# A change to a kernel

A Trainium2 kernel in raw Bass. Each change is traced through the code before it is run; then its result is given, and at the end why.

## The inputs

From the reference program:

~~~python
D_MODEL = 1024
BATCH = 1
SEQ = 1024
DEPTH = 1
HEAD_DIM_A = 128
KV_HEADS_A = 4
DILATED_GROUPS = ((128, 1), (512, 4), (2048, 16))
N_GROUPS_A = len(DILATED_GROUPS)
Q_HEADS_A = KV_HEADS_A * N_GROUPS_A
ROPE_THETA = 10000.0
GLA_HEADS = 4
GLA_DK = D_MODEL // 2 // GLA_HEADS
GLA_DV = D_MODEL // GLA_HEADS
GLA_LOWRANK = 16
GLA_GATE_TEMP = 16.0
GLA_CHUNK = 64
D_FF = -(-8 * D_MODEL // (3 * 256)) * 256
EPS = 1e-6
W_QA = Q_HEADS_A * HEAD_DIM_A
W_KA = KV_HEADS_A * HEAD_DIM_A
W_VA = KV_HEADS_A * HEAD_DIM_A
W_QB = GLA_HEADS * GLA_DK
W_KB = GLA_HEADS * GLA_DK
W_VB = GLA_HEADS * GLA_DV
W_RB = GLA_HEADS * GLA_DV
IN_SPLITS = (W_QA, W_KA, W_VA, W_QB, W_KB, W_VB, W_RB, GLA_LOWRANK, D_MODEL, D_MODEL)
D_IN = sum(IN_SPLITS)
D_OUT_A = W_VA
D_OUT_B = W_VB
kernel_name = "hybrid_dilated_attn_gla_swiglu"
_drawn_inputs = setup_inputs
def setup_inputs(seed: int = 0) -> dict:
    key = jax.random.key(seed)
    ks = jax.random.split(key, 20)
    f32 = jnp.float32
    def nrm(k, shape, scale):
        return jax.random.normal(k, shape, f32) * scale
    L = DEPTH
    return {
        "x": jax.random.normal(ks[0], (BATCH, SEQ, D_MODEL), f32),
        "positions": jax.random.randint(ks[1], (BATCH, 1), 0, 4096, dtype=jnp.int32)
                     + jnp.arange(SEQ, dtype=jnp.int32)[None, :],
        "norm1": 1.0 + nrm(ks[2], (L, D_MODEL), 0.05),
        "w_in": nrm(ks[3], (L, D_MODEL, D_IN), D_MODEL ** -0.5),
        "qn_a": 1.0 + nrm(ks[4], (L, HEAD_DIM_A), 0.05),
        "kn_a": 1.0 + nrm(ks[5], (L, HEAD_DIM_A), 0.05),
        "w_a_up": nrm(ks[6], (L, GLA_LOWRANK, W_KB), GLA_LOWRANK ** -0.5),
        "b_a": nrm(ks[7], (L, W_KB), 0.1),
        "gn_b": 1.0 + nrm(ks[8], (L, GLA_DV), 0.05),
        "w_proj_a": nrm(ks[9], (L, D_OUT_A, D_MODEL), D_OUT_A ** -0.5),
        "w_proj_b": nrm(ks[10], (L, D_OUT_B, D_MODEL), D_OUT_B ** -0.5),
        "w_out": nrm(ks[11], (L, D_MODEL, D_MODEL), 0.5 * D_MODEL ** -0.5),
        "norm2": 1.0 + nrm(ks[12], (L, D_MODEL), 0.05),
        "w_ffn_gate": nrm(ks[13], (L, D_MODEL, D_FF), D_MODEL ** -0.5),
        "w_ffn_up": nrm(ks[14], (L, D_MODEL, D_FF), D_MODEL ** -0.5),
        "w_ffn_down": nrm(ks[15], (L, D_FF, D_MODEL), 0.5 * D_FF ** -0.5),
    }
def setup_inputs(seed=0):
    import zlib
    import numpy as np
    out = dict(_drawn_inputs(seed))
    spreads = {}
    factors = {'norm1': 3.051,
     'qn_a': 8.0,
     'kn_a': 8.0,
     'w_a_up': 3.306,
     'b_a': 7.563,
     'gn_b': 7.083,
     'norm2': 2.828}
    for name, (base, spread) in spreads.items():
        noise = np.random.default_rng([zlib.crc32(name.encode()), seed]).standard_normal(out[name].shape)
        drawn = base * np.exp(spread * noise) if base else spread * noise
        out[name] = __import__('jax').numpy.asarray(drawn.astype(out[name].dtype))
    for name, factor in factors.items():
        out[name] = (out[name] * factor).astype(out[name].dtype)
    return out
~~~

## The kernel

This version passes the check below. Parts that the changes do not touch are left out, as marked.

~~~python
from contextlib import ExitStack
import concourse.bass as bass
from concourse import mybir
F32 = mybir.dt.float32
F32R = mybir.dt.float32r
I32 = mybir.dt.int32
ALU = mybir.AluOpType
ACT = mybir.ActivationFunctionType
AX = mybir.AxisListType
P = 128
HALF = 512
NEG = -1.0e30
# ... lines 13 to 18 left out
def decoder_layer(nc, x_d, pos_d, norm1_d, w_in_d, qn_d, kn_d, w_up_d, b_a_d, gn_d, w_pa_d, w_pb_d,
                  w_out_d, norm2_d, w_fg_d, w_fu_d, w_fd_d, inv_freq_d, out_d):
    S, D = x_d.shape[1], x_d.shape[2]
    NT = S // P
    NK = D // P
# ... lines 24 to 27 left out
    DV = gn_d.shape[1]
# ... lines 29 to 39 left out
    TEMP = 16.0
# ... lines 41 to 78 left out
    ident = sb("ident", [P, P])
# ... lines 80 to 82 left out
    act_hi = sb("act_hi", [P, NK, S], F32R)
    act_lo = sb("act_lo", [P, NK, S], F32R)
    sb("w_ring", [P, 3, 3, 1024])
    sb("rest_of_front", [P, 6 * 256])
    gain1, gain2 = small[:, 0:8], small[:, 8:16]
# ... lines 88 to 132 left out
    KB = 256
# ... lines 134 to 168 left out
    with ExitStack() as mem:
# ... lines 170 to 179 left out
        ab_raw = sb("ab_raw", [P, NK, LR])
        ab_w = sb("ab_w", [P, NK, 2 * LR], F32R)
# ... lines 182 to 184 left out
    xin = at(337 * KB // 2, "xin", [P, NT, D])
    xk = at(100 * KB, "xk", [P, NT, D])
# ... lines 187 to 189 left out
    wout = at(2 * NK * S + 9 * S + 2 * S // 4 + S + to_tail + 4 * S, "wout", [P, 4, 2, 1024], F32R)
# ... lines 191 to 199 left out
    with ExitStack() as mem:
# ... lines 201 to 203 left out
        wr = sb("wr", [P, 2, NK, 2 * P])
# ... lines 205 to 208 left out
        ps = sb("ps", [P, 2, 2, HALF])
# ... lines 210 to 222 left out
    def cav(j, lo, kts):
        return ca[:, j, lo, kts, :] if j < 6 else ca6[:, lo, kts, :]
    bank = [ctx.enter_context(nc.psum_tensor(f"bank{i}", [P, HALF], F32)) for i in range(5)]
    lvl_ps = ctx.enter_context(nc.psum_tensor("lvl_ps", [P, 2, HALF], F32))
    bank7 = ctx.enter_context(nc.psum_tensor("bank7", [P, HALF], F32))
    banks = [*(b[:, :] for b in bank), lvl_ps[:, 0, :], lvl_ps[:, 1, :], bank7[:, :]]
# ... lines 229 to 236 left out
    x_in = [sem(f"x_in{i}") for i in range(NT)]
    gain_in, pos_in, const_in = sem("gain_in"), sem("pos_in"), sem("const_in")
# ... lines 239 to 243 left out
    ssq_done, var_done, rstd_done, xn_done = sem("ssq_done"), sem("var_done"), sem("rstd_done"), sem("xn_done")
    nt_ready, nt_hi, nt_lo = sem("nt_ready"), sem("nt_hi"), sem("nt_lo")
# ... lines 246 to 248 left out
    st_ready, st_evac = sem("st_ready"), sem("st_evac")
# ... lines 250 to 291 left out
    J0 = 16 * (NC_IT - 2)
    def mix_banks(it, f, xh):
        if (it, f) == (0, 1):
            return 5 + xh, (4, 7)[xh]
        b = 4 if (it, f) == (NC_IT - 1, 0) else 0
        return b + xh, b + 2 + xh
    def turn_banks(tt):
# ... lines 299 to 305 stand in the diff
    ST0 = 7 * NPAIR + 2
    YM0 = 3 * NF_IT
    block = ctx.enter_context(nc.Block())
    def enter_phase(eng, k):
        eng.wait_ge(phase_end, 4 * k)
    def alone(eng):
        eng.sem_inc(passed, 1)
# ... lines 313 to 345 left out
    QK = [((0, 1), 0, 2), ((0, 1), 2, 2), ((2,), 0, 4), ((3,), 0, 4), ((4,), 0, 4), ((5,), 0, 4),
# ... lines 347 to 352 left out
    def table(t, j, halves):
        tiles, n = QK[j][0], QK[j][2]
        if len(tiles) == 2:
            return t[:, tiles[0]:tiles[0] + 2, None, :].broadcast_to([P, 2, n * halves, 64])
        return t[:, tiles[0]:tiles[0] + 1, :].broadcast_to([P, n * halves, 64])
    JOBS_B = {0: ["z0"], 1: ["z1"], 4: ["l0"], 5: ["l1"], 6: ["l2"], 7: ["l3"],
              8: ["m0", "l4"], 9: ["t0", "m1", "l5"], 10: ["t1", "m2", "l6"], 11: ["t2", "m3", "l7"]}
    HI_B = {0: [2], 1: [3], 2: [4], 4: [5, 6], 5: [7]}
    TAIL_B = {0: ["t3", "m4"], 1: ["t4", "m5"], 2: ["t5", "m6"], 3: ["t6", "m7"], 4: ["t7"]}
    def jobs_b(s, h, tail):
        own = [(j[0], int(j[1:]), h) for j in JOBS_B.get(s, [])]
        old = [(j[0], int(j[1:]), h - 1) for j in TAIL_B.get(s, [])] if tail else []
        return old + own if s == 4 else own + old
# ... lines 366 to 373 stand in the diff
        u = 2 * b + i
        g, n = u // 8, u % 8
        return g, n, (g == 0 and n > 0) or (g == 1 and n % 2 == 1)
    def tokens(t, g, n):
        if g == 0:
            return t[:, P * n:P * n + P]
# ... lines 380 to 412 left out
    SETS = (XS, XS, YS, XS, YS, XS, XS)
    def t_slot(n):
        return 4 + (n + 3) % 4
    @block.sync
    def _(sp):
        def load_v(i):
            sp.dma_start(w_raw[:, i, :].rearrange("p (kt n) -> p kt n", n=P),
# ... lines 420 to 430 stand in the diff
            if len(src.shape) == 3:
                dst = dst.rearrange("p (kt n) -> p kt n", n=P)
            sp.dma_start(dst, src).then_inc(raw_in[slot_of(k)], 16)
        def free(n):
            sp.wait_ge(lo_done, n - 2)
            alone(sp)
# ... lines 437 to 453 left out
        for xh in range(2):
# ... lines 455 to 486 left out
        def load_m(n):
# ... lines 488 to 493 left out
            cols = slice(2 * P * i + P * (k // 2), 2 * P * i + P * (k // 2) + P)
# ... lines 495 to 531 left out
        for tt in range(4):
            store_x2(tt)
        sp.wait_ge(x2_out[0], 16 * 4)
        sp.wait_ge(xn_done, 8 + 4)
        load_wr(0, 0)
        load_wr(0, 1)
        for tt in range(4, NT):
# ... lines 539 to 611 left out
    def _(pool):
        pool.dma_start(gain1, norm1_d[0].rearrange("(kt p) -> p kt", p=P),
                       allow_slow_non_contiguous=True).then_inc(gain_in, 16)
        pool.memset(ident[:, :], 0.0).then_inc(pool_const, 1)
# ... lines 616 to 622 left out
        def norm_rstd(j, size):
            for i in range(NT // size):
                cols = slice(size * i, size * i + size)
                pool.wait_ge(var_done, NT * j + size * i + size)
# ... lines 627 to 695 left out
        def pool_head(h, tail):
            def pool_d(p):
                for lv in range(8):
# ... lines 699 to 708 left out
                    if lv < 7:
# ... lines 710 to 712 left out
                        pool.tensor_tensor(dv[:, :, 0, :], ref, bv[:, :, 0, :], ALU.subtract).then_inc(d_done, 1)
                        pool.tensor_tensor(dv[:, :, 1, :], bv[:, :, 1, :], ref, ALU.subtract).then_inc(d_done, 1)
                    else:
# ... lines 716 to 718 left out
                        pool.tensor_tensor(dv, ref, bv, ALU.subtract).then_inc(d_done, 2)
# ... lines 720 to 724 left out
            for w in work:
# ... lines 726 to 731 left out
                elif w[0] == "S":
# ... lines 733 to 763 left out
        for tt in range(NT):
# ... lines 765 to 770 left out
        def t_add(p, e, j):
# ... lines 772 to 775 left out
            pool.tensor_tensor(t[j], x, y, ALU.subtract).then_inc(t_done, 1)
# ... lines 777 to 785 left out
        def y_mult(i, k):
            pool.wait_ge(evac, first_evac(1, k + 3) if isinstance(i, int) and i == 0 else 5 * (2 * i + 1) + 2 + k)
            pool.wait_ge(gs_done, 3 * i + k)
            pool.tensor_tensor(yq(k), yq(k), sg[:, k, :], ALU.mult).then_inc(ym_done, 1)
        def y_sums(i):
# ... lines 791 to 796 left out
            pool.tensor_tensor(sq[:, 3, :], a11, a21, ALU.subtract).then_inc(sum_pool, 1)
            pool.wait_ge(sum_pool, SP0 + 4 * i + 1)
            pool.tensor_tensor(sq[:, 1, :], sq[:, 0, :], a11, ALU.subtract).then_inc(sum_pool, 1)
            pool.wait_ge(sum_pool, SP0 + 4 * i + 3)
            pool.tensor_tensor(sq[:, 2, :], a12, sq[:, 1, :], ALU.subtract).then_inc(sum_pool, 1)
# ... lines 802 to 840 left out
    def _(act):
        def hi_tile(k, turn, width=1024):
            act.wait_ge(raw_in[slot_of(k)], 16 * turn)
            act.copy(w_hi[:, slot_of(k), 0:width], w_raw[:, slot_of(k), 0:width]).then_inc(hi_done, 1)
        def hi_a(slot, turn):
            act.wait_ge(raw_in[slot], 16 * turn)
            act.copy(w_hi[:, slot, :], w_raw[:, slot, :]).then_inc(hi_done, 1)
        def square(tt):
            act.wait_ge(x_in[tt], 16)
            if tt:
# ... lines 851 to 860 stand in the diff
            act.wait_ge(st_ready, j + 1)
            if j >= 2:
                act.wait_ge(gate_out[j % 2], 16 * (j // 2))
            act.copy(gbuf[:, j % 2, :], banks[j % 3]).then_inc(st_evac, 1)
            act.wait_ge(st_evac, j + 1)
            rows = P * tiles[0]
            if len(tiles) == 2:
                act.dma_start(v_d[rows:rows + 2 * P, P * c0:P * c0 + 2 * P].rearrange("(t p) c -> p t c", p=P),
                              gbuf[:, j % 2, :].rearrange("p (t c) -> p t c", t=2)).then_inc(gate_out[j % 2], 16)
# ... lines 870 to 900 stand in the diff
        act.wait_ge(pos_step, 16)
        act.activation(cos_t[:, :, :], trb[:, :, :], ACT.Sin).then_inc(sin_done, 1)
        act.preload_act_table_set("natural_log_exp_and_others")
        leave_phase(act)
        v_out(6)
        hi_a(0, 2)
        hi_a(1, 2)
        v_out(7)
        enter_phase(act, 1)
        def act_weights(h):
            for g in range(NG):
                act.wait_ge(c_diff, 3 * h + g + 1)
                act.activation(e8[:, g, :], e8[:, g, :], ACT.Exp, scale=SCALE).then_inc(c_exp, 1)
        def act_head_a(h, behind):
            base = 2 * TV + 16 * h
            act.wait_ge(st_ready, base)
            hi_a(2, 2 * h + 2)
            hi_a(3, 2 * h + 2)
            for s in range(16):
                act.wait_ge(st_ready, base + s + 1)
# ... lines 921 to 932 left out
                if s < 8:
                    for k in HI_A.get(s, []):
                        hi_a(k % 4, 2 * h + k // 4 + 2)
                if 2 <= s < 10:
                    j = s - 2
                    tiles, c0, n = QK[j]
                    act.wait_ge(t2_ready, 8 * h + j + 1)
                    act.wait_ge(s_ready, NB * h)
                    dst = qk_t[:, c0:c0 + n, P * tiles[0]:P * tiles[0] + P * len(tiles)]
                    if len(tiles) == 2:
# ... lines 943 to 946 left out
                for j in UNITS_AT.get(s, []):
# ... lines 948 to 959 left out
                for j in EXP_AT.get(s, []):
                    if j < NB:
                        act.wait_ge(neg_max, NB * h + j + 1)
                        for i in range(2):
# ... lines 964 to 967 left out
                            act.activation(t, t, ACT.Exp, bias=nmax[:, u:u + 1], scale=SCALE,
                                           accum_out=stats[:, NU + u:NU + u + 1]).then_inc(p_done, 1)
                if s >= 8:
                    for k in HI_A.get(s, []):
# ... lines 972 to 979 left out
        act.wait_ge(gate_out[0], 16 * (2 * NK + 4))
        act.wait_ge(gate_out[1], 16 * (2 * NK + 4))
        leave_phase(act)
        enter_phase(act, 2)
        def act_head(h, tail):
# ... lines 985 to 989 left out
            def act_z(xh):
# ... lines 991 to 996 left out
                act.activation(za[:, :], za[:, :], ACT.Exp, scale=-1.0).then_inc(z_ln, 1)
                act.wait_ge(z_ln, 2 * n + 1)
                act.activation(za[:, :], za[:, :], ACT.Ln, bias=1.0).then_inc(z_ln, 1)
            def act_e(p):
                for lv in range(8):
                    act.wait_ge(d_done, 64 * h + 16 * p + 2 * lv + 2)
                    t = dbuf[:, lv, :]
                    act.activation(t, t, ACT.Exp, scale=1.0 / TEMP).then_inc(e_done, 1)
# ... lines 1005 to 1007 left out
                act.activation(t, bcum[:, 2 * P * p:2 * P * p + 2 * P], ACT.Exp,
                               scale=1.0 / TEMP).then_inc(e_done, 1)
                if tail:
                    act.wait_ge(state_done, 8 * (h - 1) + 2 * p + 2)
                act.activation(elast[:, 2 * p:2 * p + 2], bcum[:, 2 * P * p + P - 1:2 * P * p + 2 * P:P],
                               ACT.Exp, scale=1.0 / TEMP).then_inc(el_done, 1)
            for s in range(2 * TB):
                k, xh = s // 2, s % 2
                if xh == 0:
                    act.wait_ge(st_ready, base + 2 * k)
                    for n in HI_B.get(k, []):
                        hi_tile(n, RB0 + 2 * h + n // 3 + 1)
                act.wait_ge(st_ready, base + s + 1)
# ... lines 1021 to 1070 left out
        def act_normed(h, j, ps):
            act.wait_ge(o_rstd, 8 * h + j + 1)
            act.wait_ge(obt_ready, 8 * h + (j - 1 if j >= 2 else 0))
            act.activation(obn[:, j % 2, :], ps[:, 0:DV], ACT.Copy,
                           scale=ost[:, 2, j:j + 1]).then_inc(obn_done, 1)
# ... lines 1076 to 1083 left out
        def split_hi(i):
# ... lines 1085 to 1088 left out
            if i == H:
                act.wait_ge(st_ready, 2 * B0 + 2 * TB * H)
# ... lines 1091 to 1149 left out
        def turned(tt):
            cols = slice(P * (tt % 4), P * (tt % 4) + P)
            for kh, b in enumerate(turn_banks(tt)):
                f = ((f11, f12), (f21, f22))[tt // 4][kh]
                act.wait_ge(nt_ready, F0 + 2 * tt + kh + 1)
                act.copy(f[:, :, cols], banks[b].rearrange("p (kt n) -> p kt n", n=P)).then_inc(nt_hi, 1)
        def a_tile_hi(tt):
            cols = slice(P * tt, P * tt + P)
            act.wait_ge(nt_hi, F0 + 2 * tt + 2)
# ... lines 1159 to 1193 left out
        for tt in range(4):
# ... lines 1195 to 1211 left out
        act.wait_ge(ssq_done, 2 * NT)
# ... lines 1213 to 1234 left out
        for tt in range(2):
# ... lines 1236 to 1322 left out
    def _(dve):
        def lo_tile(n, k, width=1024):
            dve.wait_ge(hi_done, n + 1)
            dve.tensor_tensor(w_lo[:, slot_of(k), 0:width], w_raw[:, slot_of(k), 0:width],
                              w_hi[:, slot_of(k), 0:width].bitcast(F32), ALU.subtract).then_inc(lo_done, 1)
        def lo_a(n, slot):
            dve.wait_ge(hi_done, n + 1)
            dve.tensor_tensor(w_lo[:, slot, :], w_raw[:, slot, :], w_hi[:, slot, :].bitcast(F32),
                              ALU.subtract).then_inc(lo_done, 1)
        def variance(j, size, i):
            cols = slice(size * i, size * i + size)
            dve.wait_ge(ssq_done, NT * j + size * i + size)
            dve.tensor_scalar(var[:, cols], ssq[:, cols], 1.0 / D, EPS, ALU.mult, ALU.add).then_inc(var_done, size)
# ... lines 1336 to 1365 stand in the diff
            steps[0] += 1
            ins.then_inc(pos_step, 1)
            dve.wait_ge(pos_step, steps[0])
        step(dve.tensor_copy(posf[:, :], posi[:, :]))
        step(dve.tensor_tensor(ang[:, :, :], posf[:, :, None].broadcast_to([P, NT, 64]),
                               invf[:, None, :].broadcast_to([P, NT, 64]), ALU.mult))
        for shift, t in ((0.0, tra), (0.25, trb)):
            tt_ = t[:, :, :]
            step(dve.tensor_scalar(tt_, ang[:, :, :], 1.0 / TWO_PI, shift, ALU.mult, ALU.add))
            step(dve.tensor_scalar(tt_, tt_, ROUND, -ROUND, ALU.add, ALU.add))
            r1 = red[:, :, :]
            step(dve.scalar_tensor_tensor(out=r1, in0=tt_, scalar=-PI_C1, in1=ang[:, :, :],
                                          op0=ALU.mult, op1=ALU.add))
            step(dve.scalar_tensor_tensor(out=r1, in0=tt_, scalar=-PI_C2, in1=r1, op0=ALU.mult, op1=ALU.add))
            step(dve.scalar_tensor_tensor(out=r1, in0=tt_, scalar=-PI_C3, in1=r1, op0=ALU.mult, op1=ALU.add))
# ... lines 1381 to 1385 left out
        dve.tensor_scalar(parf[:, :], parj[:, :], NEG, None, ALU.mult).then_inc(par_done, 1)
# ... lines 1387 to 1405 left out
        def merge_diffs(h):
# ... lines 1407 to 1412 left out
            for g in range(NG):
                dve.tensor_tensor(like(e8[:, g, :], g), order(st8[:, 0, g, :], g), like(mm8, g),
                                  ALU.subtract).then_inc(c_diff, 1)
        def merge_norm(h):
            for g in range(NG):
                dve.wait_ge(c_exp, 3 * h + g + 1)
                merge_step(dve.tensor_tensor(like(z8[:, g, :], g), order(st8[:, 1, g, :], g), like(e8[:, g, :], g),
                                             ALU.mult), 8 * h + 4 + g)
# ... lines 1421 to 1423 left out
            for g in range(NG):
                dve.tensor_tensor(e8[:, g, :], e8[:, g, :], z8[:, NG, :], ALU.mult).then_inc(c_wgt, 1)
        def merge_mul(h, g):
# ... lines 1427 to 1437 left out
            dve.tensor_tensor(w_, w_, u_, ALU.mult).then_inc(wb_mul, 1)
        def dve_head_a(h, behind):
            def rope(j):
# ... lines 1441 to 1448 left out
                dve.tensor_tensor(out, src, table(cos_t, j, 2), ALU.mult).then_inc(t1_cos, 1)
                half = rs[:, :, :].rearrange("p (t m) (a f) -> p t (m a) f", t=2, a=2) if len(QK[j][0]) == 2 else \
                    rs[:, :, :].rearrange("p m (a f) -> p (m a) f", a=2)
                dve.tensor_tensor(half, src, table(sin_t, j, 2), ALU.mult).then_inc(t1_cos, 1)
                dve.wait_ge(t1_cos, 2 * n + 2)
                dve.tensor_tensor(r[:, :, 0:64], r[:, :, 0:64], rs[:, :, 64:128], ALU.subtract).then_inc(rot_done, 1)
                dve.tensor_tensor(r[:, :, 64:128], r[:, :, 64:128], rs[:, :, 0:64], ALU.add).then_inc(rot_done, 1)
            def qk_norm(j):
                n = 8 * h + j
                tiles, c0, size = QK[j]
                dve.wait_ge(t1_sq, 4 * n + 4)
                dve.tensor_scalar(qk_st[:, 1, j, :], qk_st[:, 0, j, :], 1.0 / P, EPS,
                                  ALU.mult, ALU.add).then_inc(t1_var, 1)
                for k in HI_A.get(j, []):
# ... lines 1463 to 1469 left out
                for i in range(4):
                    gain = k_gain if c0 + i % size == 0 else q_gain
                    dve.scalar_tensor_tensor(out=qg[:, i, :], in0=bank_a(j)[:, P * i:P * i + P],
                                             scalar=qk_st[:, 0, j, i:i + 1],
                                             in1=gain[:, :], op0=ALU.mult, op1=ALU.mult).then_inc(t1_gain, 1)
            def dve_unit(j):
                if j < NB:
# ... lines 1477 to 1489 left out
                    dve.tensor_scalar(nmax[:, 2 * j:2 * j + 2], stats[:, 2 * j:2 * j + 2], -SCALE, None,
                                      ALU.mult).then_inc(neg_max, 1)
# ... lines 1492 to 1518 left out
        def dve_head(h, tail):
            def dve_z(xh):
# ... lines 1521 to 1530 left out
                for c in range(4):
                    cols = slice(HALF * xh + P * c, HALF * xh + P * c + P)
                    dve.tensor_tensor_scan(bcum[:, cols], zm[:, P * c:P * c + P], za[:, P * c:P * c + P], 0.0,
                                           ALU.add, ALU.subtract).then_inc(b_done, 1)
            def dve_f(p):
# ... lines 1536 to 1541 left out
                for lv in range(7):
# ... lines 1543 to 1547 left out
                    dve.tensor_tensor(fv[:, :, 1, :], qv[:, :, 1, :], ev[:, :, 1, :], ALU.mult).then_inc(f_done, 1)
                dve.wait_ge(e_done, 36 * h + 9 * p + 8)
                dve.tensor_tensor(fbuf[:, p % 2, 7, :], kf[:, cols], dbuf[:, 7, :], ALU.mult).then_inc(f_done, 1)
                dve.wait_ge(e_done, 36 * h + 9 * p + 9)
                t = qh[:, cols]
                dve.tensor_tensor(t, qf[:, cols], t, ALU.mult).then_inc(f_done, 1)
            def dve_l(c):
# ... lines 1555 to 1557 left out
                for b in range(2):
                    dve.tensor_tensor(lvm[:, 4 * b:4 * b + 4, :],
                                      lvl_ps[:, b, :].rearrange("p (l t) -> p l t", t=P),
                                      gmask[:, 4 * b:4 * b + 4, :], ALU.mult).then_inc(l_mask, 1)
# ... lines 1562 to 1594 left out
        def dve_m(h, c, ps):
            n = 8 * h + c
            dve.wait_ge(o_sq, n + 1)
            if c == 0:
                dve.tensor_copy(state[:, 1, :], ps[:, DV:2 * DV]).then_inc(state_done, 1)
            else:
                dve.wait_ge(state_done, n)
                dve.wait_ge(el_done, 4 * h + c // 2 + 1)
                dve.scalar_tensor_tensor(out=state[:, (c + 1) % 2, :], in0=state[:, c % 2, :],
                                         scalar=elast[:, c:c + 1], in1=ps[:, DV:2 * DV],
                                         op0=ALU.mult, op1=ALU.add).then_inc(state_done, 1)
            dve.tensor_scalar(ost[:, 1, c:c + 1], ost[:, 0, c:c + 1], 1.0 / DV, EPS,
                              ALU.mult, ALU.add).then_inc(o_var, 1)
        def dve_last_m(c):
            n = 8 * (H - 1) + c
            if c < 7:
                dve.wait_ge(kv_ready, n + 1)
                dve.wait_ge(state_done, n)
                dve.scalar_tensor_tensor(out=state[:, (c + 1) % 2, :], in0=state[:, c % 2, :],
                                         scalar=elast[:, c:c + 1], in1=banks[1][:, 0:DV],
                                         op0=ALU.mult, op1=ALU.add).then_inc(state_done, 1)
            dve.wait_ge(o_sq, n + 1)
            dve.tensor_scalar(ost[:, 1, c:c + 1], ost[:, 0, c:c + 1], 1.0 / DV, EPS,
                              ALU.mult, ALU.add).then_inc(o_var, 1)
        def dve_gate(h):
            dve.wait_ge(g_done, h + 1)
            for j in range(4):
# ... lines 1622 to 1624 left out
                dve.scalar_tensor_tensor(out=t, in0=t, scalar=gn[:, e:e + 1],
                                         in1=g_t[:, e, HALF * xh:HALF * xh + HALF], op0=ALU.mult,
                                         op1=ALU.mult).then_inc(ob_gated, 1)
# ... lines 1628 to 1630 left out
        def split_lo(i):
# ... lines 1632 to 1634 left out
            dve.tensor_tensor(lo, src, hi.bitcast(F32), ALU.subtract).then_inc(stage_lo, 1)
# ... lines 1636 to 1688 left out
        def normed2(tt):
# ... lines 1690 to 1694 left out
            dve.scalar_tensor_tensor(out=xn[:, :], in0=xk[:, tt, :], scalar=rstd[:, tt:tt + 1], in1=grow[:, :],
                                     op0=ALU.mult, op1=ALU.mult).then_inc(xn_done, 1)
        def a_tile_lo(tt):
            cols = slice(P * tt, P * tt + P)
            for j, f in ((0, f11), (1, f12)):
                dve.wait_ge(ah_done, 2 * tt + j + 1)
                dve.tensor_tensor(ca[:, j, 1, :, cols], f[:, :, cols], ca[:, j, 0, :, cols].bitcast(F32),
                                  ALU.subtract).then_inc(al_done, 1)
        def s1_sum(tt):
            cols = slice(P * (tt - 4), P * (tt - 4) + P)
            dve.wait_ge(nt_hi, F0 + 2 * tt + 2)
            dve.wait_ge(sum_dve, 2 * (tt - 4))
            dve.tensor_tensor(s1f[:, :, :], f21[:, :, cols], f22[:, :, cols], ALU.add).then_inc(sum_dve, 1)
        def s1_lo(tt, num):
            cols = slice(P * (tt - 4), P * (tt - 4) + P)
            dve.wait_ge(ah_done, num)
            dve.tensor_tensor(ca[:, 2, 1, :, cols], s1f[:, :, :], ca[:, 2, 0, :, cols].bitcast(F32),
                              ALU.subtract).then_inc(al_done, 1)
            dve.tensor_tensor(s2f[:, :, cols], s1f[:, :, :], f11[:, :, cols], ALU.subtract).then_inc(sum_dve, 1)
        def s2_lo(tt, num):
            cols = slice(P * (tt - 4), P * (tt - 4) + P)
            dve.wait_ge(ah_done, num)
            dve.tensor_tensor(ca[:, 3, 1, :, cols], s2f[:, :, cols], ca[:, 3, 0, :, cols].bitcast(F32),
                              ALU.subtract).then_inc(al_done, 1)
        def a_lo(j, src, num):
            for h2 in range(2):
                part = slice(2 * h2, 2 * h2 + 2)
                dve.wait_ge(ah_done, num + h2 + 1)
                dve.tensor_tensor(cav(j, 1, part), src[:, part, :], cav(j, 0, part).bitcast(F32),
                                  ALU.subtract).then_inc(al_done, 1)
        def w_lo_gu(p, e, j, last=False):
# ... lines 1726 to 1732 left out
            dve.tensor_tensor(lo, src, hi.bitcast(F32), ALU.subtract).then_inc(wlo_done, 1)
# ... lines 1734 to 1758 left out
        def t_first(p, j):
# ... lines 1760 to 1773 left out
            dve.tensor_tensor(t[j], x, y, ALU.subtract).then_inc(t_done, 1)
        for tt in range(NT):
# ... lines 1776 to 1810 left out
        dve.tensor_tensor(yq(0), ab(False, 0), sg[:, 0, :], ALU.mult).then_inc(y_done, 1)
# ... lines 1812 to 1816 left out
        dve.tensor_tensor(f21[:, :, :], f11[:, :, :], f21[:, :, :], ALU.subtract).then_inc(sum_dve, 1)
        dve.tensor_tensor(s2f[:, :, :], f12[:, :, :], s2f[:, :, :], ALU.subtract).then_inc(sum_dve, 1)
# ... lines 1819 to 1843 left out
        def pair_dve(p, e, i, last=False):
# ... lines 1845 to 1866 left out
            if e == 1:
                dve.wait_ge(sig_done, G0 + i + 1)
                room(0)
                dve.tensor_tensor(yq(0), ab(False, 0), sg[:, 0, :], ALU.mult).then_inc(y_done, 1)
# ... lines 1871 to 1897 left out
        def d_add(n):
# ... lines 1899 to 1907 left out
            if q == 2:
                dve.tensor_tensor(x, raw0, raw1, ALU.subtract).then_inc(sum_dve, 1)
            elif q == 5:
                dve.tensor_tensor(raw0, raw0, raw1, ALU.subtract).then_inc(sum_dve, 1)
            else:
                dve.wait_ge(sum_dve, SD0 + (0 if q == 3 else FK) + kt + 1)
                dve.wait_ge(wlo_done, W0 + 2 * (FK * (2 if q == 3 else 3) + kt) + 2)
                dve.tensor_tensor(x, raw0, x, ALU.subtract).then_inc(sum_dve, 1)
        def d_lo(n):
# ... lines 1917 to 1919 left out
            dve.tensor_tensor(wq_lo[:, n % 4, :], s_src, wq_hi[:, n % 4, :].bitcast(F32),
                              ALU.subtract).then_inc(wlo_done, 1)
# ... lines 1922 to 1926 left out
            dve.tensor_tensor(wq_lo[:, t_slot(n), :], t_src, wq_hi[:, t_slot(n), :].bitcast(F32),
                              ALU.subtract).then_inc(wlo_done, 1)
# ... lines 1929 to 1968 left out
    def _(pe):
        def three(ps, lhs_hi, lhs_lo, rhs_hi, rhs_lo, first, last, onto=False):
            pe.matmul(ps, lhs_hi, rhs_hi, start=first, stop=False, skip_group_check=onto)
            pe.matmul(ps, lhs_hi, rhs_lo, start=False, stop=False, skip_group_check=onto)
            return pe.matmul(ps, lhs_lo, rhs_hi, start=False, stop=last, skip_group_check=onto)
        def stream(ps, k, hi, lo, xh, kts=NK, staged=None, slot=None):
            slot = slot_of(k) if slot is None else slot
            for kt in range(kts):
                if staged is not None:
                    pe.wait_ge(stage_lo, staged + kt + 1)
                cols = slice(P * kt, P * kt + P)
                t = slice(HALF * xh, HALF * xh + HALF)
# ... lines 1981 to 2021 stand in the diff
                        pe.matmul(banks[3 + xh][0:2 * LR, :], ab_w[:, kt, :], act_hi[:, kt, t], start=(kt == 0),
                                  stop=False)
# ... lines 2024 to 2030 stand in the diff
            def pe_s(b):
                if b == 0:
                    pe.wait_ge(neg_max, NB * h)
                    pe.wait_ge(ab_done, 2)
                else:
                    pe.wait_ge(neg_max, NB * h + b - 1)
# ... lines 2037 to 2039 left out
                for i in range(2):
# ... lines 2041 to 2050 left out
                    mm = pe.matmul(o if prev else o[:, P:], q, kk, start=True, stop=True)
                mm.then_inc(s_ready, 1)
            def pe_t(b):
# ... lines 2054 to 2057 left out
                for i in range(2):
                    _, _, prev = unit(b, i)
                    for kb in range(0 if prev else 1, 2):
                        at = P * (2 * i + kb)
                        mm = pe.transpose(pt_ps[:, at:at + P], sm[:, b % 3, i, P * kb:P * kb + P], ident[:, :])
                mm.then_inc(pt_ready, 1)
            def pe_pv(b):
# ... lines 2065 to 2068 left out
                for i in range(2):
# ... lines 2070 to 2074 left out
                    mm = pe.matmul(o, vt[:, u, :], pt[:, b % 2, i, 1, :], start=not prev, stop=True)
                mm.then_inc(pv_ready, 1)
            for s in range(16):
# ... lines 2078 to 2089 left out
                if s < 8:
                    four(bank_a(s), s).then_inc(st_ready, 1)
                else:
                    stream(bank_a(s), s // 2 - 4, act_hi, act_lo, s % 2, slot=s // 2 - 4).then_inc(st_ready, 1)
                if 2 <= s < 10:
# ... lines 2095 to 2097 left out
                    for i in range(4):
                        mm = pe.transpose(banks[6][:, P * i:P * i + P], rot[:, j % 2, i, :], ident[:, :])
                    mm.then_inc(t2_ready, 1)
                for j in UNITS_AT.get(s, []):
# ... lines 2102 to 2110 left out
            pe.transpose(pt_ps[0:2 * NU, 0:P], stats[:, :], ident[:, :]).then_inc(stat_tr, 1)
# ... lines 2112 to 2115 left out
        def v_stream(ps, j):
            for i in range(2):
                toks = slice(P * (2 * j + i), P * (2 * j + i) + P)
                o = ps[:, DV * i:DV * i + DV].rearrange("p (e d) -> p e d", d=P)
                for kt in range(NK):
                    cols = slice(P * kt, P * kt + P)
                    mm = three(o, act_hi[:, kt, toks], act_lo[:, kt, toks],
                               w_hi[:, 0:3:2, cols], w_lo[:, 0:3:2, cols], kt == 0, kt == NK - 1)
            return mm
        def pe_head(h, tail):
# ... lines 2126 to 2138 left out
            def pe_l(c):
                p, cols = c // 2, slice(P * (c % 2), P * (c % 2) + P)
# ... lines 2141 to 2148 left out
                ct = slice(P * c, P * c + P)
# ... lines 2150 to 2154 left out
            for s in range(2 * TB):
# ... lines 2156 to 2159 left out
                if 4 <= s < 8:
                    v_stream(banks[xh], s - 4).then_inc(st_ready, 1)
                else:
                    stream(banks[xh], k, act_hi, act_lo, xh).then_inc(st_ready, 1)
# ... lines 2164 to 2174 left out
        def pe_m(h, c, ps=ok_ps, other=0, kv=None):
# ... lines 2176 to 2182 left out
            mm = pe.matmul(ps[:, 0:DV], att[:, c, :], vtok[:, c, :], start=True, stop=(c == 0))
            if c:
                mm = pe.matmul(ps[:, 0:DV], qh[:, P * c:P * c + P], state[:, c % 2, :], start=False, stop=True)
            if kv is None or c < 7:
                mm = pe.matmul(ps[:, DV:2 * DV] if kv is None else kv[:, 0:DV], khat[:, c, :], vtok[:, c, :],
                               start=True, stop=True)
            mm.then_inc(kv_ready, 1)
        def pe_t(h, c):
            pe.wait_ge(obn_done, 8 * h + c + 1)
            pe.wait_ge(obt_evac, 8 * h + c)
            for e in range(2):
                mm = pe.transpose(bank3[:, P * e:P * e + P], obn[:, c % 2, P * e:P * e + P], ident[:, :])
            mm.then_inc(obt_ready, 1)
# ... lines 2196 to 2208 left out
        def mix(it, f):
            for k in (2 * f, 2 * f + 1):
                n = n_of[(it, k)]
                pe.wait_ge(lo_done, C0 + n + 1)
                for xh in range(2):
# ... lines 2214 to 2218 left out
                    else:
                        stream(banks[pb_b], n, act_hi, act_lo, xh).then_inc(mix_ready, 1)
# ... lines 2221 to 2231 left out
        def down(it):
            pe.wait_ge(lo_done, C0 + n_of[(it, 5)] + 1)
            for d in range(16):
# ... lines 2235 to 2242 left out
                for kt in range(2):
                    ky, sl = 2 * (it % 2) + kt, (n_of[(it, 4)] + kt) % 3
                    mm = three(banks[4 + d % 4], y_hi[tt // 4][:, ky, cols], y_lo[tt // 4][:, ky, cols],
                               w_hi[:, sl, out], w_lo[:, sl, out], kt == 0, kt == 1)
                mm.then_inc(down_ready, 1)
        def turn(tt):
            pe.wait_ge(xn_done, NT + tt + 1)
            for kh, b in enumerate(turn_banks(tt)):
                for i in range(4):
                    mm = pe.transpose(banks[b][:, P * i:P * i + P],
                                      xn[:, HALF * kh + P * i:HALF * kh + P * i + P], ident[:, :])
                mm.then_inc(nt_ready, 1)
# ... lines 2255 to 2263 left out
        for d in range(16):
# ... lines 2265 to 2270 left out
            for kt in range(4):
                if d == 0:
                    pe.wait_ge(lo_done, C0 + N_MT + kt + 1)
                mm = three(banks[4 + d % 4], y_hi[tt // 4][:, kt, cols], y_lo[tt // 4][:, kt, cols],
                           wout[:, kt, 0, out], wout[:, kt, 1, out], kt == 0, kt == 3)
            mm.then_inc(down_ready, 1)
            if d >= 4 and d % 2 == 0:
                if d == 4:
                    pe.wait_ge(y_done, 4 * NC_IT)
                if d >= 8:
                    pe.wait_ge(nt_hi, F0 + d - 6)
                turn(d // 2 - 2)
        def product(p, e, j, start=False):
# ... lines 2284 to 2287 left out
            for kt in range(4):
                w, sl = slice(P * kt, P * kt + P), w_slot(p, j)
                mm = three(ps_, wq_hi[:, sl, w], wq_lo[:, sl, w], cav(j, 0, kt), cav(j, 1, kt),
# ... lines 2291 to 2307 left out
        pe.wait_ge(nt_hi, F0 + 10)
        product(0, 0, 0, True).then_inc(prod, 2)
        pe.wait_ge(nt_hi, F0 + 12)
# ... lines 2311 to 2332 left out
        for n in range(NSTEP):
            q, kt = n // FK, n % FK
            pe.wait_ge(wlo_done, W0 + 2 * n + 2)
            for m in range(4):
# ... lines 2337 to 2355 left out
                toks = slice(P * m, P * m + P)
                mm = three(banks[SETS[q][m]], wq_hi[:, n % 4, toks], wq_lo[:, n % 4, toks],
# ... lines 2358 to 2382 left out
~~~

## The check

Each version is built for the chip and then run in the instruction-level simulator with its race detector on. The run must end, and the outputs must be finite and agree with the reference within bounds. A version can fail by a data race, a semaphore race, a deadlock, NaN or inf, wrong values, a read of memory that it has not written, or a refusal by the build. The simulator fills memory that was never written with NaN and refuses most reads of bytes that still belong to an earlier tile.

## Change 1, to the kernel above

~~~diff
--- before.py
+++ after.py
@@ -299,7 +299,7 @@
         return ((0, 1), (2, 3), (0, 1), (2, 3), (0, 1), (2, 3), (1, 2), (4, 5))[tt]
     FIRST = [(0, 0), (1, 0), (0, 1), (1, 1), (0, 2), (1, 2), (0, 3), (1, 3), (0, 4), (1, 4), (0, 5), (1, 5), (0, 6)]
     A_NEED = {0: 8, 1: 8, 2: 14, 3: 16, 4: 18, 5: 20, 6: 22}
-    F0 = 2 * NK
+    F0 = 3 * NK
     Y0 = G0 = 4 * NC_IT
     W0 = 7 * NPAIR
     SP0, SD0 = 0, 10
@@ -366,8 +366,10 @@
     def rest_ps(c):
         return banks[4] if c % 2 else banks[7]
     N_ST = H + 2 * (H - 1)
-    def turn_bank(g):
-        return banks[g if g < 8 else 4 + g % 4]
+    def pair_bank(q, kt):
+        return banks[4 + kt // 2][:, 2 * P * (kt % 2):2 * P * (kt % 2) + 2 * P]
+    def turn_bank(kt):
+        return banks[4 + kt % 4]
     def slot_of(k):
         return k % 3
     def unit(b, i):
@@ -420,11 +422,9 @@
                          w_in[:, :, C_V + P * i:C_V + P * i + P]).then_inc(raw_in[i], 16)
         for i in range(NT):
             sp.dma_start(xin[:, i, :], x_t[:, i, :]).then_inc(x_in[i], 16)
-            if i == 3:
-                load_v(0)
-                load_v(1)
-        load_v(2)
-        load_v(3)
+            if i == 1:
+                for k in range(4):
+                    load_v(k)
         sp.dma_start(ab_raw[:, :, :], w_in[:, :, C_AB:C_AB + LR]).then_inc(ab_in, 16)
         def load(n, k, src, parts=None):
             dst = w_raw[:, slot_of(k), :] if parts is None else w_raw[:, slot_of(k), 0:parts]
@@ -851,10 +851,13 @@
                 act.wait_ge(ssq_done, tt)
             act.activation(junk[:, :], xin[:, tt, :], ACT.Square,
                            accum_out=ssq[:, tt:tt + 1]).then_inc(ssq_done, 1)
-        def norm_hi(g):
-            xh, kt = g // NK, g % NK
-            act.wait_ge(nt_ready, g + 1)
-            act.activation(act_hi[:, kt, HALF * xh:HALF * xh + HALF], turn_bank(g), ACT.Copy,
+        def norm_hi(q, kt):
+            act.wait_ge(nt_ready, NK * q + 2 * (kt // 2) + 2)
+            act.activation(act_hi[:, kt, 2 * P * q:2 * P * q + 2 * P], pair_bank(q, kt), ACT.Copy,
+                           scale=gain1[:, kt:kt + 1]).then_inc(nt_hi, 1)
+        def half_hi(kt):
+            act.wait_ge(nt_ready, 2 * NK + kt + 1)
+            act.activation(act_hi[:, kt, HALF:S], turn_bank(kt), ACT.Copy,
                            scale=gain1[:, kt:kt + 1]).then_inc(nt_hi, 1)
         def v_out(j):
             tiles, c0, n = QK[j]
@@ -870,31 +873,35 @@
             else:
                 act.dma_start(v_d[rows:rows + P, :], gbuf[:, j % 2, :]).then_inc(gate_out[j % 2], 16)
         act.preload_act_table_set("natural_log_exp_and_others")
-        for tt in range(4):
-            square(tt)
+        square(0)
+        square(1)
         hi_a(0, 1)
+        act.wait_ge(gain_in, 16)
+        norm_hi(0, 0)
+        norm_hi(0, 1)
         hi_a(1, 1)
-        act.wait_ge(gain_in, 16)
-        for g in range(8):
-            norm_hi(g)
+        for kt in range(2, NK):
+            norm_hi(0, kt)
         hi_a(2, 1)
         hi_a(3, 1)
-        for tt in range(4, 8):
+        for tt in range(2, 6):
             square(tt)
+        for kt in range(NK):
+            norm_hi(1, kt)
+        v_out(0)
+        square(6)
+        square(7)
+        v_out(1)
         act.wait_ge(ab_in, 16)
         act.copy(ab_w[:, :, 0:LR], ab_raw[:, :, :]).then_inc(ab_hi_done, 1)
-        v_out(0)
-        v_out(1)
-        for g in range(8, 12):
-            norm_hi(g)
         v_out(2)
-        for g in range(12, 16):
-            norm_hi(g)
+        for kt in range(NK):
+            half_hi(kt)
         v_out(3)
+        v_out(4)
         act.wait_ge(ab_ready, 2)
         act.copy(ab_t[:, 0:HALF], banks[3][0:2 * LR, :]).then_inc(ab_done, 1)
         act.copy(ab_t[:, HALF:S], banks[4][0:2 * LR, :]).then_inc(ab_done, 1)
-        v_out(4)
         v_out(5)
         act.wait_ge(pos_step, 9)
         act.activation(sin_t[:, :, :], tra[:, :, :], ACT.Sin).then_inc(sin_done, 1)
@@ -1336,30 +1343,41 @@
         def normed(j, size, tt):
             dve.wait_ge(rstd_done, NT * j + size * (tt // size) + size)
             dve.tensor_scalar(xin[:, tt, :], xin[:, tt, :], rstd[:, tt:tt + 1], None, ALU.mult).then_inc(xn_done, 1)
-        def norm_lo(j, g, gain):
-            xh, kt = g // NK, g % NK
-            dve.wait_ge(nt_hi, 16 * j + g + 1)
-            hs = act_hi[:, kt, HALF * xh:HALF * xh + HALF].bitcast(F32)
-            dve.scalar_tensor_tensor(out=act_lo[:, kt, HALF * xh:HALF * xh + HALF], in0=turn_bank(g),
-                                     scalar=gain[:, kt:kt + 1], in1=hs, op0=ALU.mult,
-                                     op1=ALU.subtract).then_inc(nt_lo, 1)
-        for tt in range(4):
+        def norm_lo(q, kt):
+            toks = slice(2 * P * q, 2 * P * q + 2 * P)
+            dve.wait_ge(nt_hi, NK * q + kt + 1)
+            dve.scalar_tensor_tensor(out=act_lo[:, kt, toks], in0=pair_bank(q, kt),
+                                     scalar=gain1[:, kt:kt + 1], in1=act_hi[:, kt, toks].bitcast(F32),
+                                     op0=ALU.mult, op1=ALU.subtract).then_inc(nt_lo, 1)
+        def half_lo(kt):
+            dve.wait_ge(nt_hi, 2 * NK + kt + 1)
+            dve.scalar_tensor_tensor(out=act_lo[:, kt, HALF:S], in0=turn_bank(kt),
+                                     scalar=gain1[:, kt:kt + 1], in1=act_hi[:, kt, HALF:S].bitcast(F32),
+                                     op0=ALU.mult, op1=ALU.subtract).then_inc(nt_lo, 1)
+        for tt in range(2):
             variance(0, 1, tt)
             normed(0, 1, tt)
         lo_a(0, 0)
+        norm_lo(0, 0)
+        norm_lo(0, 1)
         lo_a(1, 1)
-        for g in range(8):
-            norm_lo(0, g, gain1)
+        for kt in range(2, NK):
+            norm_lo(0, kt)
         lo_a(2, 2)
         lo_a(3, 3)
-        for tt in range(4, 8):
+        for tt in range(2, 6):
+            variance(0, 1, tt)
+            normed(0, 1, tt)
+        for kt in range(NK):
+            norm_lo(1, kt)
+        for tt in range(6, NT):
             variance(0, 1, tt)
             normed(0, 1, tt)
         dve.wait_ge(ab_hi_done, 1)
         dve.tensor_tensor(ab_w[:, :, LR:2 * LR], ab_raw[:, :, :], ab_w[:, :, 0:LR].bitcast(F32),
                           ALU.subtract).then_inc(ab_lo_done, 1)
-        for g in range(8, 16):
-            norm_lo(0, g, gain1)
+        for kt in range(NK):
+            half_lo(kt)
         dve.wait_ge(pos_in, 16 * 2)
         steps = [0]
         def step(ins):
@@ -1981,41 +1999,59 @@
                 mm = three(ps, w_hi[:, slot, cols], w_lo[:, slot, cols],
                            hi[:, kt, t], lo[:, kt, t], kt == 0, kt == kts - 1)
             return mm
-        def four(ps, j):
+        def four(ps, j, split=None, between=None):
             tiles, c0, n = QK[j]
             for i, tt in enumerate(tiles):
+                if i and between:
+                    between()
                 o = ps[:, P * n * i:P * n * i + P * n].rearrange("p (c d) -> p c d", d=P)
                 toks = slice(P * tt, P * tt + P)
                 for kt in range(NK):
+                    if split is not None and i == 0:
+                        pe.wait_ge(nt_lo, split + kt + 1)
+                    if between and len(tiles) == 1 and kt == NK // 2:
+                        between()
                     cols = slice(P * kt, P * kt + P)
                     mm = three(o, act_hi[:, kt, toks], act_lo[:, kt, toks],
                                w_hi[:, c0:c0 + n, cols], w_lo[:, c0:c0 + n, cols], kt == 0, kt == NK - 1)
             return mm
-        def turn_x(g):
-            xh, kt = g // NK, g % NK
-            pe.wait_ge(xn_done, 4 * xh + 4)
-            if g >= 8:
-                pe.wait_ge(nt_lo, 8 if g < 12 else g - 3)
-            for i in range(4):
-                mm = pe.transpose(turn_bank(g)[:, P * i:P * i + P],
-                                  xin[:, 4 * xh + i, P * kt:P * kt + P], ident[:, :])
-            mm.then_inc(nt_ready, 1)
+        def turn_one(q, kt, i):
+            return pe.transpose(pair_bank(q, kt)[:, P * i:P * i + P],
+                                xin[:, 2 * q + i, P * kt:P * kt + P], ident[:, :])
+        def turn_pair(q):
+            for i in range(2):
+                pe.wait_ge(xn_done, 2 * q + i + 1)
+                for kt in range(NK):
+                    mm = turn_one(q, kt, i)
+                    if i and kt % 2:
+                        mm.then_inc(nt_ready, 2)
+        def turn_q1():
+            pe.wait_ge(nt_lo, NK)
+            turn_pair(1)
+        def turn_late():
+            turn_half(range(4, NK))
+        def turn_half(kts):
+            pe.wait_ge(xn_done, NT)
+            for kt in kts:
+                pe.wait_ge(nt_lo, 2 * NK + kt - 3 if kt >= 4 else 2 * NK)
+                for i in range(4):
+                    mm = pe.transpose(turn_bank(kt)[:, P * i:P * i + P],
+                                      xin[:, 4 + i, P * kt:P * kt + P], ident[:, :])
+                mm.then_inc(nt_ready, 1)
         pe.wait_ge(pool_const, 2)
-        for g in range(8):
-            turn_x(g)
+        turn_pair(0)
         for j in range(8):
             if j < 2:
                 pe.wait_ge(lo_done, 2 * j + 2)
-                pe.wait_ge(nt_lo, 8)
             if j >= 3:
                 pe.wait_ge(st_evac, j - 2)
-            four(banks[j % 3], j).then_inc(st_ready, 1)
-            if j in (1, 2):
-                for g in range(4 * j + 4, 4 * j + 8):
-                    turn_x(g)
-            if j == 3:
+            four(banks[j % 3], j, {0: 0, 2: NK, 4: 2 * NK}.get(j),
+                 {1: turn_q1, 3: turn_late}.get(j)).then_inc(st_ready, 1)
+            if j == 2:
+                turn_half(range(4))
+            if j == 4:
                 pe.wait_ge(ab_lo_done, 1)
-                pe.wait_ge(nt_lo, 16)
+                pe.wait_ge(nt_lo, 3 * NK)
                 for xh in range(2):
                     t = slice(HALF * xh, HALF * xh + HALF)
                     for kt in range(NK):
@@ -2024,7 +2060,7 @@
                         mm = pe.matmul(banks[3 + xh][0:2 * LR, :], ab_w[:, kt, :], act_lo[:, kt, t], start=False,
                                        stop=(kt == NK - 1))
                     mm.then_inc(ab_ready, 1)
-            if j == 4:
+            if j == 5:
                 pe.wait_ge(ab_ready, 2)
                 pe.sem_inc(phase_end, 1)
         def pe_head_a(h, behind):
~~~

### Trace

1. Hunks in order:
- `F0` becomes `3 * NK`, the base for later `nt_ready` and `nt_hi` counts.
- `pair_bank(q, kt)` puts two kt blocks of 256 columns in one of banks 4 to 7; `turn_bank(kt)` is now `banks[4 + kt % 4]`.
- SP issues four `load_v` calls after x tile 1.
- ACT gets `norm_hi(q, kt)`, `half_hi(kt)` and a new order of squares, evacuations and copies.
- DVE gets `norm_lo(q, kt)`, `half_lo(kt)` and a new order.
- PE's `four` takes `split` and `between`; `turn_pair`, `turn_q1`, `turn_late` and `turn_half` replace `turn_x`; the ab products move behind j=4 and the phase increment behind j=5.

2. Counts. `turn_pair` adds 2 to `nt_ready` at i=1 for kt=1,3,5,7, so 8 per pair. Two pairs give 16 and eight `turn_half` steps give 24. `nt_hi` gets 8+8+8=24 and `nt_lo` the same. `F0 = 3*8 = 24` matches, so `F0 + 2*tt + kh + 1` starts above all front increments. Waits for q=0: kt=0 and 1 wait 2, kt=7 waits 8. For q=1, kt=0 waits 10. `half_hi(0)` waits 17 and `half_hi(7)` waits 24. The figures agree.

3. SP hunk. `load_v(0..3)` fill four distinct `w_raw` slots, each with its own `raw_in[i]` reaching 16. `hi_a(slot, 1)` waits 16. Moving the four loads ahead of x tiles 2 to 7 changes only arrival time.

4. Do transposes read finished data? Tile 0 needs `xn_done >= 1`, tile 1 needs 2. For q=1 the values are 3 and 4; `turn_half` waits for 8. DVE normalises tiles in order 0 to 7. `variance` and the squares keep the tile order, so `ssq_done`, `var_done` and `rstd_done` thresholds still name the right tile. `gain1` is waited on by ACT with `gain_in` 16, and DVE comes behind `nt_hi`.

5. Can PE overwrite a bank that is still being read? For q=1, `turn_q1` waits `nt_lo >= 8`, so every DVE read of q=0, and ACT's read before it, has ended. `turn_half(range(4))` waits 16. At kt=4 the wait is 17, meaning bank 4 was read by `half_lo(0)`; at kt=7 it is 20, meaning bank 7 was. The ab products write banks 3 and 4 after `nt_lo >= 24`. Within a pair, bank 4 receives its last transpose at i=1, kt=1, before the increment that releases ACT; later transposes go to banks 5, 6 and 7. PE against readers is closed.

6. Do products read `act_lo` early? j=0 waits `nt_lo` 1 to 8 in tile 0, and tile 1 follows. j=1 uses the same tiles. j=2 waits 9 to 16, j=3 uses tile 3 from the same pair, j=4 waits 17 to 24, and j=5 follows. Weights: j=0 waits `lo_done` 2, j=1 waits 4. The interrupted accumulation of j=3 is in bank 0 while its `between` writes banks 4 to 7, so no has_written bits of the open group are cleared.

7. Is there a cycle? PE in the middle of j=1 needs `nt_lo` 8 and `xn_done` 4. DVE reaches these after `lo_a(3, 3)` and tiles 2 and 3; ACT's squares 2 to 5 precede `v_out(0)`. PE in j=2 needs `nt_lo` 16; ACT's `norm_hi(1, *)` also precede `v_out(0)`. `turn_half` needs tiles 6 and 7: ACT squares them behind `v_out(0)`, which needs only `st_ready` 1. In j=3 `turn_late` needs `half_lo(0)`, then `half_hi(0)`, behind `v_out(2)`, which needs `st_ready` 3 from j=2. DVE's `ab_hi_done` is supplied before that. `v_out(3)` follows all `half_hi`, matching PE. `v_out(4)` needs `st_ready` 5, issued before the ab products, and PE j=5 needs `st_evac` 3. No cycle shows.

8. Phase increment: PE now signals behind j=5, after `ab_ready` 2. ACT's `v_out(5)` needs `st_ready` 6, which j=5 gives, and leaves its phase before `v_out(6)`. The signal comes later than before, so it frees memory no earlier. Other users of literal `nt_lo` thresholds, if any, are in lines left out.

9. Do ACT and DVE ever touch one bank together? `pair_bank(0, 0)` is bank 4, columns 0 to 255; `pair_bank(0, 1)` is `4 + 1//2 = 4`, columns 256 to 511. ACT issues `norm_hi(0, 0)` and then `norm_hi(0, 1)`, with `nt_ready >= 2` already met by the first. The end of `norm_hi(0, 0)` makes `nt_hi` 1. DVE's `norm_lo(0, 0)` waits only `nt_hi >= 1`, then reads bank 4 on all 128 partitions, while ACT reads bank 4 for kt=1. No wait of ACT names `nt_lo`, and none of DVE asks for `nt_hi` 2.

10. Could DVE be kept away by something else? Before `norm_lo(0, 0)` stands `lo_a(0, 0)`, which waits `hi_done` 1, met before either `norm_hi`. It can delay DVE for a time but orders nothing. The middle pair kt=2,3 in bank 5 has the same shape: `norm_lo(0, 2)` waits `nt_hi` 3 while ACT starts `norm_hi(0, 3)`. The last, q=1 with kt=6,7 in bank 7, waits 15 while the sixteenth copy runs. The old code gave each g its own bank, so the copy and the subtraction met in different banks; `half_hi` and `half_lo` still do.

11. Is read against read harmful? The Trainium skill's PSUM page says any two different engines in one bank and quadrant at once raise `PSUM_COLLISION`, ScalarE read with VectorE read included, even on disjoint columns. The columns here are disjoint but the bank and all four quadrants coincide. Elsewhere `dve_m` waits `o_sq` before reading the other half of `ps`, so that pair is ordered.

12. Weighing: counts, slot reuse and progress hold on the printed lines. The one open place is the unordered pair of ACT and DVE reads in banks 4 to 7, eight times over the two pairs. The forecast is a PSUM bank conflict, first in bank 4 between `norm_hi(0, 1)` and `norm_lo(0, 0)`; the doubt is whether the detector counts two reads.

Verdict before the run: it fails with a data race (chance of passing: 36 in 100).

### Result

The version failed with a data race.

~~~text
PsumBankConflict: PSUM bank conflict (core 0): DVE READ(bank4) and the earlier Activation READ(bank4) both use PSUM bank 4, partitions 0-31, and nothing orders them: the earlier instruction is Activation instruction #5 and engine DVE is only synchronized with Activation instructions through #4.
Prior Instruction I-1702 : ACT Activation wait:S[nt_ready]>=2 out=[dt.float32r@act_hi_set+1024:[[8192, 128], [1, 256]]] in=[dt.float32@bank4_set+256:[[512, 128], [1, 256]], 0, dt.float32@small_set+1:[[128, 128], [1, 1]], 0] func=ActivationFunctionType.Copy  update:S[nt_hi]++1
Current Instruction I-4536 : DVE TensorScalarPtr wait:S[nt_hi]>=1 out=[dt.float32r@act_lo_set:[[8192, 128], [1, 256]]] in=[dt.float32@bank4_set:[[512, 128], [1, 256]], dt.float32@small_set:[[128, 128], [1, 1]], dt.float32@act_hi_set:[[8192, 128], [1, 256]]] op0=AluOpType.mult reverse0=False op1=AluOpType.subtract reverse1=False apply_transpose=False is_tensor_scalar_addr=False is_scalar_tensor_tensor=True is_tensor_tensor_scan=False negate_second_output=False  update:S[nt_lo]++1
~~~

## Trying a fix

Steps 9 to 11 found this: in the message, ACT I-1702 is `norm_hi(0, 1)`, waiting `nt_ready` 2, and DVE I-4536 is `norm_lo(0, 0)`, waiting only `nt_hi` 1. DVE must wait for both copies of its bank, in both pairs.

~~~diff
--- before.py
+++ after.py
@@ -1346,5 +1346,5 @@
         def norm_lo(q, kt):
             toks = slice(2 * P * q, 2 * P * q + 2 * P)
-            dve.wait_ge(nt_hi, NK * q + kt + 1)
+            dve.wait_ge(nt_hi, NK * q + 2 * (kt // 2) + 2)
             dve.scalar_tensor_tensor(out=act_lo[:, kt, toks], in0=pair_bank(q, kt),
                                      scalar=gain1[:, kt:kt + 1], in1=act_hi[:, kt, toks].bitcast(F32),
~~~

The waits become 2, 2, 4, 4 up to 16, so both ACT reads of a bank precede both DVE reads. PE refills these banks only after `nt_lo` 8 and 16. ACT's second copy needs nothing from DVE, and `norm_hi(0, 1)` stands before `hi_a(1, 1)`, so no cycle arises. No counts change. The remaining doubt is a second fault in left-out lines, such as a literal threshold or a reuse of bank 4 after the ab copy; it weighs little. Chance of passing: 82 in 100.

The patched version passed the check.

The pass confirms that the raised wait orders the reads in banks 4 to 7, though it was not run on a chip. It cures the fault and gives up the overlap of ACT's second copy with DVE's first subtraction. "DVE must wait for both copies" is false: ACT's odd copy could wait on `nt_lo`. "ACT's second copy needs nothing from DVE" is too: its transposes need `xn_done`. The forecast's doubt guessed at left-out lines.

## Why change 1 failed

The rule is the Trainium skill's PSUM page: a bank collision goes by bank and quadrant, so reads of disjoint columns collide too, and colliding reads mostly return wrong data. Before the change each g of a group of four had its own bank, so a wait for the one copy was enough. A chip run would be harmed whenever the reads overlap (not run).

The trace in hindsight. Step 9 decided it, and step 11 supplied the rule for two reads from the skill page. Recounted: `nt_ready`, `nt_hi` and `nt_lo` each reach 24, equal to `F0`; in the failing version the q=1, kt=6 wait is 15, and in the patched version 16. One clause of step 9 is false as written: "none of DVE asks for `nt_hi` 2". `norm_lo(0, 1)` waits `nt_hi` 2, but it stands behind `norm_lo(0, 0)` on DVE and so does not hold that read back; the conclusion stands. Step 10's "The old code gave each g its own bank" is too wide: g 4, 8 and 12 all used bank 4, and only within a group turned together were the banks distinct. Its conclusion also stands, because PE's waits on `nt_lo` kept those groups apart. The result settles the doubt of step 12, "whether the detector counts two reads": it does. Step 8 left literal `nt_lo` thresholds in omitted lines open; the patched version keeps the same totals and passed.

To carry over. When a change packs two work items into the same quadrants of one PSUM bank, check that every access by one engine to either item is ordered against every access by another engine to either, here ACT's read of the second against DVE's read of the first; disjoint columns and read-only access do not help.
